# A change to a kernel

A Trainium2 kernel in raw Bass. Each change is traced through the code before it is run; then its result is given, and at the end why.

## The inputs

From the reference program:

~~~python
D_MODEL = 1024
BATCH = 1
SEQ = 1024
DEPTH = 2
GRID_W = 64
CTX_LEN = 256
N_BRANCH = 4
BR_WIDTH = 256
MLA_HEADS = 4
MLA_NOPE = 64
MLA_ROPE = 32
MLA_V = 64
MLA_Q_LORA = 256
MLA_KV_LORA = 128
GMLP_GROUPS = 4
GMLP_CHUNK = 128
DIFF_HEADS = 4
DIFF_D = 32
DN_HEADS = 4
DN_DK = 64
DN_DV = 64
DN_CONV = 3
DN_CHUNK = 64
Q_BLOCK = 128
ROPE_BASE = 10000.0
LN_EPS = 1e-6
DEEPNORM_ALPHA = (2 * DEPTH) ** 0.25
DEEPNORM_BETA = (8 * DEPTH) ** -0.25
MLA_COLS = MLA_Q_LORA + MLA_KV_LORA + MLA_ROPE
GMLP_COLS = 2 * BR_WIDTH
DIFF_COLS = 3 * DIFF_HEADS * 2 * DIFF_D
DN_COLS = 3 * BR_WIDTH + 4 * DN_HEADS
GATE_COLS = N_BRANCH * BR_WIDTH
IN_COLS = MLA_COLS + GMLP_COLS + DIFF_COLS + DN_COLS + GATE_COLS
IN_SPLITS = [MLA_COLS, MLA_COLS + GMLP_COLS, MLA_COLS + GMLP_COLS + DIFF_COLS,
             MLA_COLS + GMLP_COLS + DIFF_COLS + DN_COLS]
kernel_name = "hybrid_mla_gmlp_diff_deltanet_prefix"
~~~

The reference program's inputs, by name, type and shape:

~~~text
x: float32 [1, 1024, 1024]
c: float32 [1, 1024]
ctx: float32 [1, 256, 1024]
c_ctx: float32 [1024]
w_mod: float32 [2, 1024, 3072]
b_mod: float32 [2, 3072]
w_in: float32 [2, 1024, 3504]
mla_q_norm: float32 [2, 256]
mla_w_uq: float32 [2, 256, 384]
mla_kv_norm: float32 [2, 128]
mla_w_ukv: float32 [2, 128, 512]
gmlp_ln_g: float32 [2, 256]
gmlp_w_s: float32 [2, 4, 128, 128]
gmlp_b_s: float32 [2, 4, 128]
diff_lq1: float32 [2, 32]
diff_lk1: float32 [2, 32]
diff_lq2: float32 [2, 32]
diff_lk2: float32 [2, 32]
diff_norm_g: float32 [2, 64]
dn_conv_w: float32 [2, 3, 768]
dn_a_log: float32 [2, 2, 4]
dn_dt_bias: float32 [2, 2, 4]
dn_norm_g: float32 [2, 64]
w_gate: float32 [2, 4, 1024, 1024]
w_branch: float32 [2, 4, 256, 1024]
w_out: float32 [2, 1024, 1024]
ln_g: float32 [2, 1024]
ln_b: float32 [2, 1024]
~~~

## The kernel

This version passes the check below. Parts that the changes do not touch are left out, as marked.

~~~python
from contextlib import ExitStack, contextmanager
import concourse.bass as bass
from concourse import mybir
F32 = mybir.dt.float32
F32R = mybir.dt.float32r
ALU = mybir.AluOpType
ACT = mybir.ActivationFunctionType
AX = mybir.AxisListType
ds = bass.ds
P = 128
D = 1024
KD = D // P
CTX, SEQ = 256, 1024
ROWS = CTX + SEQ
NT = ROWS // P
CT = CTX // P
DEPTH = 2
BR = 256
HEADS = 4
NOPE, ROPE = 64, 32
QK = NOPE + ROPE
HD = 64
MAPS = 2 * HEADS
EPS = 1e-6
ALPHA = (2 * DEPTH) ** 0.25
CHUNKS = [(0, CTX), (CTX, 512), (CTX + 512, 512)]
T_MLA, T_DIFF, T_DN, T_GATE = 0, 4, 8, 14
R_GMLP, R_DV, R_AB, R_COLS = 0, 512, 768, 784
V_BMOD, V_QN, V_KVN, V_CONV, V_COLS = 0, 24, 26, 27, 45
# ... lines 30 to 32 left out
class Tally:
    def __init__(self, sem, base=0, i=None, per=0):
        self.sem, self.base, self.i, self.per, self.k = sem, base, i, per, 0
    def did(self, ins):
        self.k += 1
        ins.then_inc(self.sem, 1)
# ... lines 39 to 46 left out
PHASES = []
@contextmanager
def phase(nc, *names):
    PHASES.append(names)
    sems = [nc.alloc_semaphore(f"{n}_{len(PHASES)}") for n in names]
    with nc.Block() as block:
        yield (block, *sems)
    nc.clear_and_free_semaphores(sems)
    nc.all_engine_barrier()
# ... lines 56 to 61 left out
class Dense:
    SLOTS = 4
    AHEAD = 2
    def __init__(self, nc, m, l, st):
# ... lines 66 to 70 left out
        sb = lambda n, s, d=F32: st.enter_context(nc.sbuf_tensor(f"{n}_ds{l}", s, d))
# ... lines 72 to 75 left out
        sems = [nc.alloc_semaphore(f"dense_{n}_{l}") for n in ("w_in", "high", "low", "made", "moved", "stored")]
        self.w_in, self.high, self.low, self.made, self.moved, self.stored = self.sems = sems
# ... lines 78 to 80 left out
    def free(self):
        assert self.q == self.total and self.chunk == self.units * len(self.chunks) and self.half == 2 * self.units
        self.nc.clear_and_free_semaphores(self.sems)
# ... lines 84 to 90 left out
    def bank(self, chunk):
        return self.banks[(chunk - self.start // KD) % len(self.banks)]
    def ready(self, point):
        low = self.start if self.end > self.start else 0
        limit = min(self.upto(point), max(low, self.end - 2 * KD))
        done = self.end == self.total and point is None
        return 2 * self.units if done else 2 * min(self.units, limit // self.per + self.AHEAD)
    def load(self, sp, point=None, most=None):
        want = min(2 * self.units, self.ready(point) + 1) if most is None else most
        while self.loaded < want:
            u, k = self.loaded // 2, self.loaded % 2 * 4
            m = self.m
            if self.loaded:
                sp.wait_ge(self.low, self.loaded)
            src = m.d_win[self.l, T_GATE + u][:, k:k + 4] if u < 8 else m.d_wmerge[self.l, u - 8][:, k:k + 4]
            sp.dma_start(self.raw[:], src).then_inc(self.w_in, 16)
            self.loaded += 1
    def tensor(self, pe, point=None):
        m, n = self.m, len(self.chunks)
        while self.q < self.upto(point):
# ... lines 111 to 115 left out
            if c == 0 and k % 4 == 0:
                pe.wait_ge(self.low, 2 * u + k // 4 + 1)
            s = (2 * u + k // 4) % self.SLOTS
            mm = split_products(pe, m.ps[:, self.bank(chunk), 0:width], self.wh[:, s, k % 4],
                                self.wl[:, s, k % 4], m.hh[:, k, at:at + width], m.hl[:, k, at:at + width],
# ... lines 121 to 124 left out
    def move(self, act, point=None):
        m, n = self.m, len(self.chunks)
        while (self.chunk + 1) * KD <= self.upto(point):
# ... lines 128 to 133 left out
            act.activation(self.out[:, 0:width], m.ps[:, self.bank(chunk), 0:width], ACT.Copy).then_inc(self.moved, 1)
            act.wait_ge(self.moved, chunk + 1)
            act.dma_start(m.d_raw[:, u, at:at + width], self.out[:, 0:width]).then_inc(self.stored, 16)
            self.chunk += 1
    def cut(self, pool, point=None, most=None):
        n = len(self.chunks)
        while self.half < (self.ready(point) if most is None else most):
            u, s = self.half // 2, self.half % self.SLOTS
            pool.wait_ge(self.w_in, 16 * (self.half + 1))
            if u >= self.AHEAD:
                pool.wait_ge(self.made, (u - self.AHEAD + 1) * n)
            pool.tensor_copy(self.wh[:, s], self.raw[:]).then_inc(self.high, 1)
# ... lines 146 to 305 stand in the diff
        w = sb("w", [P, 2, KD, P])
        wh = sb("wh", [P, 2, KD, P], F32R)
        wl = sb("wl", [P, 2, KD, P], F32R)
        n = len(chunks)
        ph = phase(nc, "w_in0", "w_in1", "w_high", "w_low", "made", "free_a", "free_d")
        with ph as (block, w_in0, w_in1, w_high, w_low, made, free_a, free_d):
            w_in = [w_in0, w_in1]
            per = [sum((s * n + c) % 2 == e for s in range(2) for c in range(n)) for e in range(2)]
            order = [(s, c) for s in range(2) for c in range(n)]
# ... lines 315 to 317 left out
            def _(sp):
                for s in range(2):
                    sp.dma_start(w[:, s], m.d_win[l, first + s]).then_inc(w_in[s], 16)
                if tiles > 2:
                    with sp.Fori(1, tiles // 2) as i:
                        for s in range(2):
                            sp.wait_ge(w_low, i * 2 + (s - 1))
                            sp.dma_start(w[:, s], m.d_win[l, i * 2 + (first + s)]).then_inc(w_in[s], 16)
            def moves(eng, e, copy):
                eng.sem_inc(free_a if e == 0 else free_d, per[e])
                def cut(i, s):
                    eng.wait_ge(w_in[s], i * 16 + 16)
                    if e == 0:
                        eng.wait_ge(made, i * (2 * n) + (s + 1) * n)
                        eng.activation(wh[:, s], w[:, s], ACT.Copy).then_inc(w_high, 1)
                    else:
                        eng.wait_ge(w_high, i * 2 + (s + 1))
                        eng.tensor_tensor(wl[:, s], w[:, s], wh[:, s].bitcast(F32), ALU.subtract).then_inc(w_low, 1)
                def body(i, last):
                    for s in range(2):
                        for c, (at, width) in enumerate(chunks):
                            if c == 1 and not (last and s == 1):
                                cut(i + s, 1 - s)
                            if (s * n + c) % 2 == e:
                                eng.wait_ge(made, i * (2 * n) + (2 * n + s * n + c + 1))
                                ins = copy(out[:, i * 2 + s, at:at + width], m.ps[:, s * n + c, 0:width])
                                ins.then_inc(free_a if e == 0 else free_d, 1)
# ... lines 345 to 350 left out
            def _(act):
                moves(act, 0, lambda o, i: act.activation(o, i, ACT.Copy))
            @block.vector
            def _(dve):
                moves(dve, 1, lambda o, i: dve.tensor_copy(o, i))
# ... lines 356 to 369 left out
def turn_out(nc, m, l, branch, y_rows, y_t, tiles, y_ready, turned, copied, stored):
    def tensor(pe):
        for n, t in enumerate(tiles):
# ... lines 373 to 377 left out
            mm.then_inc(turned, 1)
    def vector(dve, n, t):
        dve.wait_ge(turned, n + 1)
# ... lines 381 to 383 left out
        at = tiles[0] * P
# ... lines 385 to 388 left out
def gating_mlp(nc, m, l):
# ... lines 390 to 392 left out
    with ExitStack() as st:
        sb = lambda n, s, d=F32: st.enter_context(nc.sbuf_tensor(f"{n}_gm{l}", s, d))
# ... lines 395 to 402 left out
        stats = sb("stats", [P, NT, 6])
        mv = sb("mv", [P, NT, 2])
        std = sb("std", [P, NT])
        rstd = sb("rstd", [P, NT])
        ph = phase(nc, "w_in0", "w_in1", "w_in2", "small_in", "w_high", "w_low", "made", "gelu", "kept", "stat", "std_done",
                   "dve_step", "v_ready", "mixed", "y_ready", "turned", "copied", "stored")
        with ph as (block, w_in0, w_in1, w_in2, small_in, w_high, w_low, made, gelu, kept, stat, std_done,
                    dve_step, v_ready, mixed, y_ready, turned, copied, stored):
            w_in = [w_in0, w_in1, w_in2]
            turn, copy_turned, store = turn_out(nc, m, l, 1, lambda t: z[:, t, 1], y_t, tiles,
                                                y_ready, turned, copied, stored)
            @block.sync
            def _(sp):
                for k in range(KD):
                    if k >= 3:
                        sp.wait_ge(w_low, k - 2)
                    sp.dma_start(w[:, k % 3], m.d_winr[l, k]).then_inc(w_in[k % 3], 16)
                sp.dma_start(ws[:], m.d_ws[l]).then_inc(small_in, 16)
                sp.dma_start(bs[:], m.d_bs[l]).then_inc(small_in, 16)
                sp.dma_start(g[:], m.d_bvec[l:l + 1, B_GLN:B_GLN + BR].to_broadcast([P, BR])).then_inc(small_in, 16)
                fill.load(sp)
                store(sp)
# ... lines 425 to 438 left out
            def _(pool):
                fill.cut(pool)
# ... lines 441 to 469 left out
            def _(dve):
# ... lines 471 to 474 left out
                for t in range(NT):
# ... lines 476 to 478 left out
                    if t in tiles:
                        dve.wait_ge(gelu, t + 1 - tiles[0])
                        step.then(dve, dve.bn_stats(stats[:, t], z[:, t, 1]))
                        ins = dve.bn_aggr(mv[:, t], stats[:, t])
# ... lines 483 to 490 left out
                for n, t in enumerate(tiles):
                    dve.wait_ge(mixed, n + 1)
                    for h in range(HEADS):
                        part = slice(h * HD, (h + 1) * HD)
# ... lines 495 to 502 left out
        sb = lambda n, s, d=F32: st.enter_context(nc.sbuf_tensor(f"{n}_{name}{l}", s, d))
# ... lines 504 to 508 left out
        std = sb("std", [P, 2, 512])
# ... lines 510 to 513 left out
            def _(sp):
                fill.load(sp)
# ... lines 516 to 541 left out
            def _(act):
                for n, (grp, c) in enumerate(steps):
                    width = chunks[c][1]
                    act.wait_ge(summed, n + 1)
                    if n >= 2:
                        act.wait_ge(inverted, n - 1)
                    act.activation(std[:, n % 2, 0:width], m.ps[:, n % 2, 0:width], ACT.Sqrt, bias=m.eps[:, 0:1],
                                   scale=1.0 / mean(grp)).then_inc(rooted, 1)
                    fill.move(act, n)
                fill.move(act)
# ... lines 552 to 570 left out
        sb = lambda n, s, d=F32: st.enter_context(nc.sbuf_tensor(f"{n}_{name}{l}", s, d))
# ... lines 572 to 578 left out
            def _(sp):
                sp.dma_start(cos[:], m.d_rope).then_inc(table_in, 16)
                sp.dma_start(perm[:], m.d_const[:, C_PERM]).then_inc(table_in, 16)
                fill.load(sp)
# ... lines 583 to 595 left out
            def _(act):
                for n in range(len(steps)):
                    fill.move(act, n + 1)
                fill.move(act)
# ... lines 600 to 627 left out
        sb = lambda n, s, d=F32: st.enter_context(nc.sbuf_tensor(f"{n}_ex{l}", s, d))
# ... lines 629 to 631 left out
        for at, width in CHUNKS:
# ... lines 633 to 644 left out
        for n, (width, _, outs) in enumerate(jobs):
# ... lines 646 to 651 left out
            def _(sp):
                sp.dma_start(wq[:], m.d_wuq[l]).then_inc(w_in, 16)
                sp.dma_start(wkv[:], m.d_wukv[l]).then_inc(w_in, 16)
            @block.tensor
            def _(pe):
                pe.wait_ge(w_in, 32)
                for n, (width, pairs, _) in enumerate(jobs):
                    if n >= 6:
                        pe.wait_ge(moved_a, moved_of(0, n - 6))
                        pe.wait_ge(moved_d, moved_of(1, n - 6))
                    for a, (lhs, rhs) in enumerate(pairs):
                        mm = pe.matmul(m.ps[:, n % 6, 0:width], lhs, rhs, start=a == 0, stop=a == len(pairs) - 1)
                    mm.then_inc(made, 1)
            @block.scalar
            def _(act):
                for n, out, rows, width in moves[0]:
                    act.wait_ge(made, n + 1)
                    act.activation(out, m.ps[rows, n % 6, 0:width], ACT.Copy).then_inc(moved_a, 1)
            @block.vector
            def _(dve):
                for n, out, rows, width in moves[1]:
                    dve.wait_ge(made, n + 1)
                    dve.tensor_copy(out, m.ps[rows, n % 6, 0:width]).then_inc(moved_d, 1)
# ... lines 675 to 677 left out
        def _(act):
            for h in range(HEADS):
                act.activation(k[NOPE:QK, h], raw[0:ROPE, 3], ACT.Copy)
        @block.vector
        def _(dve):
            for h in range(HEADS):
                dve.tensor_copy(q[NOPE:QK, h], qr[h * ROPE:(h + 1) * ROPE, :])
# ... lines 685 to 697 left out
        sb = lambda n, s, d=F32: st.enter_context(nc.sbuf_tensor(f"{n}_{name}{l}_{t0}", s, d))
# ... lines 699 to 702 left out
        own = sb("own", [P, HEADS])
        by = sb("by", [P, 2 * P]) if maps == 1 else None
# ... lines 705 to 945 left out
        sb = lambda n, s, d=F32: st.enter_context(nc.sbuf_tensor(f"{n}_la{l}", s, d))
# ... lines 947 to 1002 left out
        def _(pe):
            pe.wait_ge(table_in, 32)
            for n, (x, c) in enumerate(steps):
                at, width = CHUNKS[c]
                if n >= 2:
                    pe.wait_ge(with_sin, n - 1)
                pe.matmul(m.ps[:, n % 2, 0:width], perm, x[:, at:at + width], start=True, stop=True).then_inc(swapped, 1)
                fill.tensor(pe, n + 1)
            fill.tensor(pe)
        @block.gpsimd
        def _(pool):
            pool.wait_ge(table_in, 32)
            for n, (x, c) in enumerate(steps):
                at, width = CHUNKS[c]
                if n >= 2:
                    pool.wait_ge(rotated, n - 1)
                pool.tensor_tensor(b[:, n % 2], x[:, at:at + width], cos[:, 0, at - CTX:at - CTX + width], ALU.mult
                                   ).then_inc(with_cos, 1)
                fill.cut(pool, n - 2)
            fill.cut(pool)
# ... lines 1023 to 1067 left out
        sb = lambda n, s, d=F32: st.enter_context(nc.sbuf_tensor(f"{n}_da{l}", s, d))
# ... lines 1069 to 1093 left out
        sb = lambda n, s, d=F32: st.enter_context(nc.sbuf_tensor(f"{n}_{name}{l}", s, d))
        gain = sb("gain", [P, 1])
        sq = sb("sq", [P, 2, 512])
        std = sb("std", [P, 2, 512])
# ... lines 1098 to 1112 left out
            def _(pool):
                for n, (j, at, width) in enumerate(steps):
                    if n >= 2:
                        pool.wait_ge(summed, n - 1)
                    x = y_t[:, j, at:at + width]
                    pool.tensor_tensor(sq[:, n % 2, 0:width], x, x, ALU.mult).then_inc(squared, 1)
                    fill.cut(pool, n - 2)
                fill.cut(pool)
# ... lines 1121 to 1138 left out
            def _(act):
                for n, (j, at, width) in enumerate(steps):
                    act.wait_ge(summed, n + 1)
                    if n >= 2:
                        act.wait_ge(inverted, n - 1)
                    act.activation(std[:, n % 2, 0:width], m.ps[:, n % 4, 0:width], ACT.Sqrt, scale=1.0 / HD,
                                   bias=m.eps[:, 0:1] if tot is None else 0.0).then_inc(rooted, 1)
                    fill.move(act, n)
                fill.move(act)
# ... lines 1148 to 1164 left out
def convolve(nc, m, l, qkv):
    with nc.sbuf_tensor(f"acc_cv{l}", [P, 2, ROWS], F32) as acc, phase(nc, "scaled", "convolved", "dve_step", "silu") as (
# ... lines 1167 to 1202 left out
        def _(pe):
            fill.tensor(pe)
        @block.gpsimd
        def _(pool):
            fill.cut(pool)
        @block.sync
        def _(sp):
            fill.load(sp)
# ... lines 1211 to 1213 left out
        def _(pe):
            for t in range(NT):
                if t >= 4:
                    pe.wait_ge(moved_d if t % 2 else moved_a, (t - 4) // 2 + 1)
                for j in range(4):
                    mm = pe.transpose(m.ps[:, t % 4, j * P:(j + 1) * P], qkv[:, 2 + j, t * P:(t + 1) * P], m.ident)
                mm.then_inc(turned, 1)
        @block.scalar
        def _(act):
            for t in range(0, NT, 2):
                act.wait_ge(turned, t + 1)
                act.activation(kv[:, t], m.ps[:, t % 4], ACT.Copy).then_inc(moved_a, 1)
        @block.vector
        def _(dve):
            for t in range(1, NT, 2):
                dve.wait_ge(turned, t + 1)
                dve.tensor_copy(kv[:, t], m.ps[:, t % 4]).then_inc(moved_d, 1)
# ... lines 1231 to 1234 left out
        sb = lambda n, s, d=F32: st.enter_context(nc.sbuf_tensor(f"{n}_dg{l}", s, d))
# ... lines 1236 to 1245 left out
        row_t = sb("rows", [NT * MAPS, 3, P])
# ... lines 1247 to 1252 left out
            def _(sp):
                sp.dma_start(vecs[:], m.d_bvec[l:l + 1, B_ALOG:B_ALOG + 16].to_broadcast([P, 16])).then_inc(loaded, 16)
                sp.dma_start(tri[:], m.d_const[:, C_TRIF:C_TRIF + 2]).then_inc(loaded, 16)
                fill.load(sp)
                sp.wait_ge(rows_copied, 1)
                sp.dma_start(m.d_rows.rearrange("a n c -> n a c"), row_t[:]).then_inc(rows_out, 16)
                sp.wait_ge(rows_out, 16)
# ... lines 1260 to 1307 left out
            def _(pool):
                fill.cut(pool)
# ... lines 1310 to 1321 left out
def delta_rule(nc, m, l, qkv, kv, o, g):
# ... lines 1323 to 1330 left out
    with ExitStack() as st:
        sb = lambda n, s, d=F32: st.enter_context(nc.sbuf_tensor(f"{n}_dr{l}", s, d))
        joins = sb("joins", [P, JOINS, P])
        pair = sb("pair", [P, 2, P])
        strict = sb("strict", [P, 2, P])
        inc = sb("inc", [P, 2, P])
        both = lambda n, shape: [sb(f"{n}{d}", shape) for d in range(2)]
        R = both("R", [P, 2, HEADS, P])
        A, TT = (both(n, [P, HEADS, P]) for n in ("A", "TT"))
        T = both("T", [P, 2, HEADS, HD])
# ... lines 1341 to 1343 left out
        S = both("S", [P, 2, 2, HD])
# ... lines 1345 to 1519 left out
                        mm.then_inc(sem["turned"][d], 1)
# ... lines 1521 to 1630 left out
                        act.wait_ge(sem["turned"][d], s + 1)
# ... lines 1632 to 1705 left out
                            dve.wait_ge(sem["turned"][d], s - 1)
# ... lines 1707 to 1774 left out
        sb = lambda n, s, d=F32: st.enter_context(nc.sbuf_tensor(f"{n}_dn{l}", s, d))
# ... lines 1776 to 1791 left out
    SLOTS = 3
# ... lines 1793 to 1795 left out
        sb = lambda n, s, d=F32: st.enter_context(nc.sbuf_tensor(f"{n}_ag{l}", s, d))
        gate = sb("gate", [P, SLOTS, 512])
        y = sb("y", [P, SLOTS, 512])
        with phase(nc, *[f"in{s}" for s in range(SLOTS)], "silu", "gated", "y_high", "y_low") as (block, *sems):
# ... lines 1800 to 1802 left out
            def _(sp):
                sp.wait_ge(fill.stored, 16 * 8 * len(fill.chunks))
                for n, (j, at, width) in enumerate(pieces):
                    if n >= SLOTS:
                        sp.wait_ge(y_low, n - SLOTS + 1)
                    sp.dma_start(gate[:, n % SLOTS, 0:width], m.d_raw[:, j, at:at + width]).then_inc(into[n % SLOTS], 16)
                    sp.dma_start(y[:, n % SLOTS, 0:width], m.d_y[:, j, at:at + width]).then_inc(into[n % SLOTS], 16)
                    fill.load(sp, n - SLOTS)
                fill.load(sp)
# ... lines 1812 to 1827 left out
                def low(n):
                    j, at, width = pieces[n]
                    dve.wait_ge(y_high, n + 1)
                    dve.tensor_tensor(yl[:, j, at:at + width], y[:, n % SLOTS, 0:width], yh[:, j, at:at + width].bitcast(F32),
                                      ALU.subtract).then_inc(y_low, 1)
# ... lines 1833 to 1840 left out
            def _(pe):
                fill.tensor(pe)
            @block.gpsimd
            def _(pool):
                fill.cut(pool)
def merge(nc, m, l):
# ... lines 1847 to 1849 left out
    with ExitStack() as st:
        sb = lambda n, s, d=F32: st.enter_context(nc.sbuf_tensor(f"{n}_mg{l}", s, d))
# ... lines 1852 to 1857 left out
        LOGITS, TERMS = 4, 2
# ... lines 1859 to 1863 left out
        with phase(nc, "w_in", "w_high", "w_low", "sigm", "branched", "multiplied", "added", "stored0", "stored1",
# ... lines 1865 to 1907 left out
                def cut(f):
                    act.wait_ge(w_in, 16 * (f + 1))
                    if f >= 2:
                        act.wait_ge(branched, (f - 1) * 4 * n_c)
                    act.activation(wh[:, f % 2], w[:], ACT.Copy).then_inc(w_high, 1)
# ... lines 1913 to 1936 left out
            def _(dve):
                def cut(f):
                    dve.wait_ge(w_high, f + 1)
                    dve.tensor_tensor(wl[:, f % 2], w[:], wh[:, f % 2].bitcast(F32), ALU.subtract).then_inc(w_low, 1)
                cut(0)
                for u, (f, b, n) in enumerate(products):
# ... lines 1943 to 1956 left out
                    if out_piece(u):
                        i, k, part = out_piece(u)
# ... lines 1959 to 1964 left out
            def _(pool):
                for u, (f, b, n) in enumerate(products):
# ... lines 1967 to 1973 left out
                    own = acc[:, f % 2, at:at + width]
                    pool.tensor_tensor(own, own, term[at_term % TERMS][:, 0:width], ALU.add).then_inc(added, 1)
def output(nc, m, l, out):
    tiles = range(0 if l < DEPTH - 1 else CT, NT)
    src = m.d_x if l == 0 else m.d_x1
    wo_h, wo_l = m.hh[:, :, 0:D], m.hl[:, :, 0:D]
    AHEAD = 4
    with ExitStack() as st:
        sb = lambda n, s, d=F32: st.enter_context(nc.sbuf_tensor(f"{n}_ou{l}", s, d))
# ... lines 1983 to 1989 left out
        stats = sb("stats", [P, NT, 2, 6])
        mv = sb("mv", [P, NT, 2])
        std = sb("std", [P, NT])
        rstd = sb("rstd", [P, NT])
        with phase(nc, "small_in", "a_high", "a_low", "made",
# ... lines 1995 to 1998 left out
            a_in, x_in, stored = rest[:AHEAD], rest[AHEAD:], [stored0, stored1]
# ... lines 2000 to 2004 left out
            def _(sp):
                def rows_in(n):
                    t = tiles[n]
                    sp.dma_start(acc[:, n % AHEAD], m.d_acc[:, :, t * P:(t + 1) * P]).then_inc(a_in[n % AHEAD], 16)
                    sp.dma_start(x[:, n % AHEAD], src[t * P:(t + 1) * P, :]).then_inc(x_in[n % AHEAD], 16)
                rows_in(0)
                rows_in(1)
                sp.dma_start(gate[:], m.d_gate.rearrange("(c t) p -> c (t p)", c=2).rearrange(
                    "(a c) n -> a c n", a=1).to_broadcast([P, 2, D])).then_inc(small_in, 16)
                sp.dma_start(lng[:], m.d_bvec[l:l + 1, 0:2 * D].rearrange("a (c n) -> a c n", c=2
                                                                          ).to_broadcast([P, 2, D])).then_inc(small_in, 16)
# ... lines 2016 to 2028 left out
            def _(act):
                def high(n):
# ... lines 2031 to 2033 left out
                    act.activation(ah[:, n % 2], acc[:, n % AHEAD], ACT.Copy).then_inc(a_high, 1)
                high(0)
                for n, t in enumerate(tiles):
                    if n >= 1:
                        high(n)
                    if n >= 1:
                        act.wait_ge(var_done, n)
                        act.activation(std[:, n - 1:n], mv[:, n - 1, 1:2], ACT.Sqrt, bias=m.eps[:, 0:1]
                                       ).then_inc(std_done, 1)
                n = len(tiles)
                act.wait_ge(var_done, n)
                act.activation(std[:, n - 1:n], mv[:, n - 1, 1:2], ACT.Sqrt, bias=m.eps[:, 0:1]).then_inc(std_done, 1)
# ... lines 2046 to 2058 left out
            def _(dve):
                step = Tally(dve_step)
                then = lambda ins: step.then(dve, ins)
                def low(n):
                    dve.wait_ge(a_high, n + 1)
                    dve.tensor_tensor(al[:, n % 2], acc[:, n % AHEAD], ah[:, n % 2].bitcast(F32), ALU.subtract
                                      ).then_inc(a_low, 1)
                low(0)
                dve.wait_ge(small_in, 32)
                for n, t in enumerate(tiles):
# ... lines 2069 to 2073 left out
                    dve.wait_ge(x_in[n % AHEAD], 16 * (n // AHEAD + 1))
# ... lines 2075 to 2079 left out
                    ins = dve.scalar_tensor_tensor(out=r[:, s], in0=x[:, n % AHEAD], scalar=ALPHA, in1=r[:, s], op0=ALU.mult,
                                                   op1=ALU.add)
                    ins.then_inc(used, 1)
                    dve.wait_ge(used, n + 1)
                    for j in range(2):
                        ins = dve.bn_stats(stats[:, n, j], r[:, s, 512 * j:512 * j + 512])
                    then(ins)
                    dve.bn_aggr(mv[:, n], stats[:, n]).then_inc(var_done, 1)
                    dve.wait_ge(std_done, n + 1)
# ... lines 2089 to 2091 left out
                    dve.tensor_tensor(r[:, s], r[:, s], lng[:, 1], ALU.add).then_inc(row_done, 1)
def build(nc, d_x, d_c, d_const, d_rope, d_vec, d_bvec, d_wmod, d_win, d_winr, d_ws, d_bs, d_wuq, d_wukv,
          d_wmerge, d_wout, out, kind="Internal"):
    m = Mem()
    m.d_x, m.cvec, m.d_const, m.d_rope, m.d_vec, m.d_bvec, m.d_wmod = d_x, d_c, d_const, d_rope, d_vec, d_bvec, d_wmod
    m.d_win, m.d_winr, m.d_ws, m.d_bs, m.d_wuq, m.d_wukv = d_win, d_winr, d_ws, d_bs, d_wuq, d_wukv
    m.d_wmerge, m.d_wout = d_wmerge, d_wout
    m.d_x1 = nc.dram_tensor("x1", [ROWS, D], F32, kind=kind).ap()
    m.d_gate = nc.dram_tensor("gate_rows", [16, P], F32, kind=kind).ap()
# ... lines 2101 to 2103 left out
    m.d_qk = nc.dram_tensor("turned_qk", [P, 4, ROWS], F32, kind=kind).ap()
    m.d_acc = nc.dram_tensor("merged", [P, KD, ROWS], F32, kind=kind).ap()
    with ExitStack() as st:
        sb = lambda n, s, d=F32: st.enter_context(nc.sbuf_tensor(n, s, d))
        m.ps = st.enter_context(nc.psum_tensor("ps", [P, 8, 512], F32))
        const = sb("const", [P, 3, P])
        m.ident, m.ones, m.blocks = const[:, 0], const[:, 1], const[:, 2]
        m.eps = sb("eps", [P, 1])
        m.vec = sb("vec", [P, V_COLS])
        m.shift = sb("shift", [P, KD, 2])
        m.scale = sb("scale", [P, KD, 2])
        m.gate_c = sb("gate_c", [P, 16])
        m.dv = sb("dv", [P, NT, BR])
        m.ab = sb("ab", [P, NT, 16])
        m.hh = sb("hh", [P, KD, ROWS], F32R)
        m.hl = sb("hl", [P, KD, ROWS], F32R)
        with phase(nc, "loaded") as (block, loaded):
            @block.sync
            def _(sp):
                sp.dma_start(const[:, 0:2], d_const[:, C_ID:C_ID + 2]).then_inc(loaded, 16)
                sp.dma_start(const[:, 2], d_const[:, C_BLK]).then_inc(loaded, 16)
                sp.wait_ge(loaded, 32)
            @block.vector
# ... lines 2127 to 2136 stand in the diff
                delta_net(nc, m, l)
                merge(nc, m, l)
                m.dense.free()
            output(nc, m, l, out)
        return m
def layouts(x, c, ctx, c_ctx, w_mod, b_mod, w_in, mla_q_norm, mla_w_uq, mla_kv_norm, mla_w_ukv, gmlp_ln_g, gmlp_w_s,
            gmlp_b_s, diff_lq1, diff_lk1, diff_lq2, diff_lk2, diff_norm_g, dn_conv_w, dn_a_log, dn_dt_bias, dn_norm_g,
            w_gate, w_branch, w_out, ln_g, ln_b):
    import numpy as np
    L = DEPTH
    A = np.asarray
    w_in, w_mod, w_gate, w_branch = A(w_in), A(w_mod), A(w_gate), A(w_branch)
    def blocks(w):
        n, k, c = w.shape
        return np.ascontiguousarray(w.reshape(n, k // P, P, c // P, P).transpose(0, 3, 2, 1, 4))
    def columns(v):
        return v.reshape(L, -1, P).transpose(0, 2, 1)
    dn0 = 416 + 512 + 768
    zero = np.zeros((L, D, P - ROPE), np.float32)
    w_t = np.concatenate([w_in[:, :, 0:416], zero, w_in[:, :, 928:928 + 512], w_in[:, :, dn0:dn0 + 768],
                          w_in[:, :, dn0 + 784:]], axis=2)
    w_r = np.concatenate([w_in[:, :, 416:928], w_in[:, :, 928 + 512:928 + 768],
                          w_in[:, :, dn0 + 768:dn0 + 784]], axis=2)
    uq = A(mla_w_uq).reshape(L, 2, P, HEADS, QK)
    uq = np.concatenate([uq[..., NOPE:].reshape(L, 2, P, HEADS * ROPE), uq[..., :NOPE].reshape(L, 2, P, HEADS * NOPE)],
                        axis=3).transpose(0, 2, 1, 3)
    ukv = A(mla_w_ukv).reshape(L, P, HEADS, 2, HD).transpose(0, 1, 3, 2, 4).reshape(L, P, 2 * HEADS * HD)
    gate_t = np.stack([blocks(w_gate[:, b]) for b in range(4)], axis=2)
    branch_t = np.stack([blocks(w_branch[:, b]) for b in range(4)], axis=2)
    merge_t = np.concatenate([gate_t, branch_t], axis=4).reshape(L, KD * 4, P, KD + 2, P)
    pad = np.zeros((L, 2, P, KD + 2, P), np.float32)
    conv = A(dn_conv_w).reshape(L, 3, 6, P).transpose(0, 3, 1, 2).reshape(L, P, 18)
    vec = np.concatenate([columns(A(b_mod)), columns(A(mla_q_norm)), columns(A(mla_kv_norm)), conv], axis=2)
    bvec = np.concatenate([A(ln_g), A(ln_b), A(gmlp_ln_g), A(diff_norm_g), A(dn_norm_g), A(diff_lq1), A(diff_lk1),
                           A(diff_lq2), A(diff_lk2), A(dn_a_log).reshape(L, 8), A(dn_dt_bias).reshape(L, 8)], axis=1)
# ... lines 2172 to 2179 left out
    for v in range(JOINS + 1):
        b = 1 << v
        joins = (i // (2 * b) == j // (2 * b)) & (i // b % 2 == 1) & (j // b % 2 == 0)
        for d in range(2):
            if v == 0:
                const[C_PAIR + d] = joins.T if d == 0 else joins
            else:
                own = joins if d == 0 else joins.T
                const[C_JOIN + v - 1, :, d * HD:(d + 1) * HD] = np.concatenate([own[:HD, :HD], own[HD:, HD:]])
    for d in range(2):
        const[C_STRICT + d] = (i < j) if d == 0 else (i > j)
    at = np.arange(SEQ, dtype=np.float32)
    line, col = np.floor(at / 64).astype(np.float32), at % 64
    freq = (np.float32(10000.0) ** (-np.arange(0, 16, 2, dtype=np.float32) / np.float32(16))).astype(np.float32)
    angle = np.concatenate([np.tile(freq[:, None] * line[None], (2, 1)), np.tile(freq[:, None] * col[None], (2, 1))])
    sign = np.where(np.arange(32) % 16 < 8, -1.0, 1.0).astype(np.float32)[:, None]
    rope = np.stack([np.tile(np.cos(angle), (4, 1)), np.tile(np.sin(angle) * sign, (4, 1))], axis=1)
    f = lambda a: np.ascontiguousarray(a, dtype=np.float32)
# ... lines 2198 to 2204 stand in the diff
    }
def kernel(**inputs):
    import numpy as np
    import concourse.bacc as bacc
    from concourse.bass_utils import run_bass_kernel_spmd
    nc = bacc.Bacc("TRN2", target_bir_lowering=False, num_devices=1)
    arrays = layouts(**inputs)
    aps = {n: nc.dram_tensor(f"in_{n}", list(a.shape), mybir.dt.from_np(a.dtype), kind="ExternalInput").ap()
           for n, a in arrays.items()}
    out = nc.dram_tensor("out_x", [SEQ, D], F32, kind="ExternalOutput").ap()
    build(nc, out=out, **aps)
    r = run_bass_kernel_spmd(nc, [{f"in_{n}": a for n, a in arrays.items()}], core_ids=[0])
    return r.results[0]["out_x"].reshape(1, SEQ, D)
~~~

## The check

Each version is built for the chip and then run in the instruction-level simulator with its race detector on. The run must end, and the outputs must be finite and agree with the reference within bounds. A version can fail by a data race, a semaphore race, a deadlock, NaN or inf, wrong values, a read of memory that it has not written, or a refusal by the build. The simulator fills memory that was never written with NaN and refuses most reads of bytes that still belong to an earlier tile.

## Change 1, to the kernel above

~~~diff
--- before.py
+++ after.py
@@ -146,160 +146,176 @@
             pool.wait_ge(self.high, self.half + 1)
             pool.tensor_tensor(self.wl[:, s], self.raw[:], self.wh[:, s].bitcast(F32), ALU.subtract).then_inc(self.low, 1)
             self.half += 1
-def modulation(nc, m, l):
-    TOGETHER = 4
-    LOADS = 24 // TOGETHER
+def modulated_rows(nc, m, l):
+    RING, GROUPS, PAIR = 3, 3, 2 * P
+    GATE_SUMS, ON_DVE = 4, 6
+    ON_ACT = KD - ON_DVE
+    src = m.d_x if l == 0 else m.d_x1
+    n_pairs = NT // 2
     with ExitStack() as st:
-        sb = lambda n, s, d=F32: st.enter_context(nc.sbuf_tensor(f"{n}_mod{l}", s, d))
-        w = sb("w", [P, 24, KD, P])
+        sb = lambda n, s, d=F32: st.enter_context(nc.sbuf_tensor(f"{n}_mr{l}", s, d))
+        x = sb("x", [P, NT, D])
+        w = sb("w", [P, RING, GROUPS, 2, 512])
+        h = sb("h", [P, 2, KD, PAIR])
         c = sb("c", [P, KD, 2])
-        sc = sb("sc", [P, KD, 2])
+        sc = sb("sc", [P, KD, 32])
+        rows = h[0:32 * GROUPS, 1].rearrange("p k c -> p (k c)")[:, 0:D].rearrange("p (b c) -> p b c", b=2)
         gt = sb("gt", [16, P])
-        rows = sb("rows", [2, LOADS, TOGETHER * P])
-        ph = phase(nc, "c_in", "silu", "rows_made", "rows_copied", "mod_done", "mod_added", "gate_t", "gate_copied", "gate_out",
-                   *[f"w_in{s}" for s in range(LOADS)])
-        with ph as (block, c_in, silu, rows_made, rows_copied, mod_done, mod_added, gate_t, gate_copied, gate_out, *w_in):
-            @block.sync
-            def _(sp):
-                sp.dma_start(c[:], m.cvec).then_inc(c_in, 16)
-                sp.dma_start(m.vec[:], m.d_vec[l]).then_inc(c_in, 16)
-                for s in range(LOADS):
-                    own = slice(s * TOGETHER, (s + 1) * TOGETHER)
-                    sp.dma_start(w[:, own], m.d_wmod[l, own].rearrange("t p k c -> p t k c")).then_inc(w_in[s], 16)
-                sp.wait_ge(gate_copied, 1)
-                sp.dma_start(m.d_gate, gt[:]).then_inc(gate_out, 16)
-                sp.wait_ge(gate_out, 16)
-            @block.scalar
-            def _(act):
-                act.wait_ge(c_in, 32)
-                act.activation(sc[:], c[:], ACT.Silu).then_inc(silu, 1)
-            @block.tensor
-            def _(pe):
-                pe.wait_ge(silu, 1)
-                def turn(s):
-                    pe.wait_ge(rows_copied, s + 1)
-                    for t in range(TOGETHER):
-                        at = 2 * (s * TOGETHER + t)
-                        mm = pe.transpose(m.ps[:, 7, at:at + 2], rows[:, s, t * P:(t + 1) * P], m.ident[0:2, 0:2])
-                    return mm
-                for s in range(LOADS):
-                    pe.wait_ge(w_in[s], 16)
-                    for k in range(KD):
-                        mm = pe.matmul(m.ps[0:2, s, :], sc[:, k], w[:, s * TOGETHER:(s + 1) * TOGETHER, k],
-                                       start=k == 0, stop=k == KD - 1)
-                    mm.then_inc(rows_made, 1)
-                    if s > 0:
-                        turn(s - 1)
-                mm = turn(LOADS - 1)
-                mm.then_inc(mod_done, 1)
-                pe.wait_ge(mod_added, 1)
-                pe.transpose(m.ps[0:16, 1, 0:P], m.gate_c[:], m.ident).then_inc(gate_t, 1)
-            @block.vector
-            def _(dve):
-                dve.wait_ge(c_in, 32)
-                for s in range(LOADS):
-                    dve.wait_ge(rows_made, s + 1)
-                    dve.tensor_copy(rows[:, s], m.ps[0:2, s, :]).then_inc(rows_copied, 1)
-                dve.wait_ge(mod_done, 1)
-                mod = m.ps[:, 7, 0:48].rearrange("p (t c) -> p t c", c=2)
-                bias = m.vec[:, V_BMOD:V_BMOD + 24].rearrange("p (t a) -> p t a", a=1)
-                dve.tensor_tensor(m.gate_c[:].rearrange("p (c t) -> p t c", c=2), mod[:, 16:24],
-                                  bias[:, 16:24].to_broadcast([P, 8, 2]), ALU.add).then_inc(mod_added, 1)
-                dve.tensor_tensor(m.shift[:], mod[:, 0:8], bias[:, 0:8].to_broadcast([P, 8, 2]), ALU.add)
-                dve.scalar_tensor_tensor(out=m.scale[:], in0=mod[:, 8:16], scalar=1.0,
-                                         in1=bias[:, 8:16].to_broadcast([P, 8, 2]), op0=ALU.add, op1=ALU.add)
-                dve.wait_ge(gate_t, 1)
-                dve.tensor_copy(gt[:], m.ps[0:16, 1, 0:P]).then_inc(gate_copied, 1)
-def normalise_rows(nc, m, l):
-    SLOTS = 3
-    src = m.d_x if l == 0 else m.d_x1
-    with ExitStack() as st:
-        sb = lambda n, s, d=F32: st.enter_context(nc.sbuf_tensor(f"{n}_ln{l}", s, d))
-        x = sb("x", [P, SLOTS, D])
-        h = sb("h", [P, 2, KD, P])
         stats = sb("stats", [P, NT, 2, 6])
         mv = sb("mv", [P, NT, 2])
         std = sb("std", [P, NT])
         rstd = sb("rstd", [P, NT])
-        ph = phase(nc, *[f"x_in{s}" for s in range(SLOTS)], "var_done", "std_done", "dve_step", "xhat",
-                   "turned", "scaled_d", "scaled_a", "high", "low")
+        ph = phase(nc, "c_in", "vec_in", "zeroed", "silu", "sums_made", "sums_copied", "sums_turned", "mod_ready", "gate_added",
+                   "gate_turned", "gate_copied", "gate_out", "var_done", "std_done", "dve_step", "xhat", "turned",
+                   "scaled_d", "scaled_a", "high", "low_d", "low_p", "w_used", *[f"x_in{t}" for t in range(NT)],
+                   *[f"w_in{s}" for s in range(RING)])
         with ph as (block, *sems):
-            x_in = sems[:SLOTS]
-            var_done, std_done, dve_step, xhat, turned, scaled_d, scaled_a, high, low = sems[SLOTS:]
+            (c_in, vec_in, zeroed, silu, sums_made, sums_copied, sums_turned, mod_ready, gate_added, gate_turned, gate_copied,
+             gate_out, var_done, std_done, dve_step, xhat, turned, scaled_d, scaled_a, high, low_d, low_p, w_used) = sems[:23]
+            x_in, w_in = sems[23:23 + NT], sems[23 + NT:]
+            def bank(g, k):
+                return m.ps[:, 4 * (g % 2) + k // 2, k % 2 * PAIR:(k % 2 + 1) * PAIR]
+            def pair(t, g):
+                return t[:, :, g * PAIR:(g + 1) * PAIR]
             @block.sync
             def _(sp):
+                sp.dma_start(c[:], m.cvec).then_inc(c_in, 16)
+                sp.dma_start(m.vec[:], m.d_vec[l]).then_inc(vec_in, 16)
                 for t in range(NT):
-                    if t >= SLOTS:
-                        sp.wait_ge(turned, t - SLOTS + 1)
-                    sp.dma_start(x[:, t % SLOTS], src[t * P:(t + 1) * P, :]).then_inc(x_in[t % SLOTS], 16)
-                    if t in (2, 5, 7, 9):
+                    sp.dma_start(x[:, t], src[t * P:(t + 1) * P, :]).then_inc(x_in[t], 16)
+                for k in range(KD):
+                    if k >= RING:
+                        sp.wait_ge(w_used, k - RING + 1)
+                    sp.dma_start(w[:, k % RING], m.d_wmod[l, k].rearrange("p (g b c) -> p g b c", g=GROUPS, b=2)
+                                 ).then_inc(w_in[k % RING], 16)
+                    if k % 2 and m.dense.loaded < GATE_SUMS:
                         m.dense.load(sp, None, m.dense.loaded + 1)
                 m.dense.load(sp)
+                sp.wait_ge(gate_copied, 1)
+                sp.dma_start(m.d_gate, gt[:]).then_inc(gate_out, 16)
+                sp.wait_ge(gate_out, 16)
             @block.gpsimd
             def _(pool):
+                pool.memset(sc[:], 0.0).then_inc(zeroed, 1)
+                m.dense.cut(pool, None, GATE_SUMS)
+                for g in range(n_pairs):
+                    for n, (at, to) in enumerate(((0, 4), (4, ON_DVE))):
+                        pool.wait_ge(high, 2 * g + n + 1)
+                        pool.tensor_tensor(pair(m.hl, g)[:, at:to], h[:, g % 2, at:to], pair(m.hh, g)[:, at:to].bitcast(F32),
+                                           ALU.subtract).then_inc(low_p, 1)
+            @block.tensor
+            def _(pe):
+                def turn(g):
+                    pe.wait_ge(xhat, 2 * g + 2)
+                    if g == 1:
+                        pe.wait_ge(mod_ready, 1)
+                        pe.wait_ge(gate_copied, 1)
+                    if g >= 2:
+                        pe.wait_ge(scaled_d, ON_DVE * (g - 1))
+                        pe.wait_ge(scaled_a, ON_ACT * (g - 1))
+                    for k in range(KD):
+                        for t in range(2):
+                            mm = pe.transpose(bank(g, k)[:, t * P:(t + 1) * P], x[:, 2 * g + t, k * P:(k + 1) * P], m.ident)
+                        if k % 2:
+                            mm.then_inc(turned, 1)
+                turn(0)
+                pe.wait_ge(silu, 1)
+                for k in range(KD):
+                    pe.wait_ge(w_in[k % RING], 16 * (k // RING + 1))
+                    for b in range(2):
+                        for g in range(GROUPS):
+                            mm = pe.matmul(m.ps[32 * g:32 * g + 32, 6 + b], sc[:, k], w[:, k % RING, g, b],
+                                           start=k == 0, stop=k == KD - 1)
+                    mm.then_inc(w_used, 1)
+                for b in range(2):
+                    pe.wait_ge(sums_copied, b + 1)
+                    for s in range(4):
+                        mm = pe.transpose(m.ps[:, 4 + b, s * 32 * GROUPS:(s + 1) * 32 * GROUPS],
+                                          rows[:, b, s * P:(s + 1) * P], m.ident[0:32 * GROUPS, 0:32 * GROUPS])
+                mm.then_inc(sums_turned, 1)
+                pe.wait_ge(gate_added, 1)
+                pe.transpose(m.ps[0:16, 6, 0:P], m.gate_c[:], m.ident).then_inc(gate_turned, 1)
+                for g in range(1, n_pairs):
+                    turn(g)
+            @block.scalar
+            def _(act):
+                act.wait_ge(c_in, 16)
+                act.wait_ge(zeroed, 1)
+                act.activation(sc[:, :, 0:2], c[:], ACT.Silu).then_inc(silu, 1)
                 for t in range(NT):
-                    pool.wait_ge(high, t + 1)
-                    pool.tensor_tensor(m.hl[:, :, t * P:(t + 1) * P], h[:, t % 2],
-                                       m.hh[:, :, t * P:(t + 1) * P].bitcast(F32), ALU.subtract).then_inc(low, 1)
-                    if t in (1, 3, 5, 7):
-                        m.dense.cut(pool, None, m.dense.half + 1)
+                    act.wait_ge(var_done, t + 1)
+                    act.activation(std[:, t:t + 1], mv[:, t, 1:2], ACT.Sqrt, bias=m.eps[:, 0:1]).then_inc(std_done, 1)
+                act.wait_ge(mod_ready, 1)
+                for g in range(n_pairs):
+                    col = 0 if g >= CT // 2 else 1
+                    if g >= 2:
+                        act.wait_ge(low_d, g - 1)
+                    for k in range(ON_DVE, KD):
+                        act.wait_ge(turned, 4 * g + k // 2 + 1)
+                        act.activation(h[:, g % 2, k], bank(g, k), ACT.Identity, bias=m.shift[:, k, col:col + 1],
+                                       scale=m.scale[:, k, col:col + 1]).then_inc(scaled_a, 1)
+                    for n, done in enumerate((4, ON_DVE)):
+                        act.wait_ge(scaled_d, ON_DVE * g + done)
+                        if n:
+                            act.wait_ge(scaled_a, ON_ACT * (g + 1))
+                        act.activation(pair(m.hh, g)[:, 4 * n:4 * n + 4], h[:, g % 2, 4 * n:4 * n + 4], ACT.Copy
+                                       ).then_inc(high, 1)
             @block.vector
             def _(dve):
                 step = Tally(dve_step)
-                def part(t):
-                    dve.wait_ge(turned, t + 1)
-                    if t >= 2:
-                        dve.wait_ge(high, t - 1)
-                        dve.wait_ge(low, t - 1)
-                    g = 0 if t >= CT else 1
-                    for k in range(4):
-                        ins = dve.tensor_scalar(h[:, t % 2, k], m.ps[:, 2 * (t % 2), k * P:(k + 1) * P],
-                                                m.scale[:, k, g:g + 1], m.shift[:, k, g:g + 1], ALU.mult, ALU.add)
-                    ins.then_inc(scaled_d, 1)
-                for t in range(NT):
-                    xs = x[:, t % SLOTS]
-                    dve.wait_ge(x_in[t % SLOTS], 16 * (t // SLOTS + 1))
+                def stat(t):
+                    dve.wait_ge(x_in[t], 16)
                     for j in range(2):
-                        ins = dve.bn_stats(stats[:, t, j], xs[:, 512 * j:512 * j + 512])
+                        ins = dve.bn_stats(stats[:, t, j], x[:, t, 512 * j:512 * j + 512])
                     step.then(dve, ins)
                     dve.bn_aggr(mv[:, t], stats[:, t]).then_inc(var_done, 1)
+                def unit(t):
                     dve.wait_ge(std_done, t + 1)
                     step.then(dve, dve.reciprocal(rstd[:, t:t + 1], std[:, t:t + 1]))
-                    dve.tensor_scalar(xs, xs, mv[:, t, 0:1], rstd[:, t:t + 1], ALU.subtract, ALU.mult).then_inc(xhat, 1)
-                    if t >= 1:
-                        part(t - 1)
-                part(NT - 1)
-            @block.tensor
-            def _(pe):
+                    dve.tensor_scalar(x[:, t], x[:, t], mv[:, t, 0:1], rstd[:, t:t + 1], ALU.subtract, ALU.mult
+                                      ).then_inc(xhat, 1)
                 for t in range(NT):
-                    pe.wait_ge(xhat, t + 1)
-                    if t >= 2:
-                        pe.wait_ge(scaled_d, t - 1)
-                        pe.wait_ge(scaled_a, t - 1)
-                    for k in range(KD):
-                        mm = pe.transpose(m.ps[:, 2 * (t % 2) + k // 4, (k % 4) * P:(k % 4 + 1) * P],
-                                          x[:, t % SLOTS, k * P:(k + 1) * P], m.ident)
-                    mm.then_inc(turned, 1)
-            @block.scalar
-            def _(act):
-                def part(t):
-                    act.wait_ge(turned, t + 1)
-                    if t >= 2:
-                        act.wait_ge(low, t - 1)
-                    g = 0 if t >= CT else 1
-                    for k in range(4, KD):
-                        ins = act.activation(h[:, t % 2, k], m.ps[:, 2 * (t % 2) + 1, (k - 4) * P:(k - 3) * P],
-                                             ACT.Identity, bias=m.shift[:, k, g:g + 1], scale=m.scale[:, k, g:g + 1])
-                    ins.then_inc(scaled_a, 1)
-                    act.wait_ge(scaled_a, t + 1)
-                    act.wait_ge(scaled_d, t + 1)
-                    act.activation(m.hh[:, :, t * P:(t + 1) * P], h[:, t % 2], ACT.Copy).then_inc(high, 1)
-                for t in range(NT):
-                    act.wait_ge(var_done, t + 1)
-                    act.activation(std[:, t:t + 1], mv[:, t, 1:2], ACT.Sqrt, bias=m.eps[:, 0:1]).then_inc(std_done, 1)
-                    if t >= 1:
-                        part(t - 1)
-                part(NT - 1)
+                    stat(t)
+                    if t:
+                        unit(t - 1)
+                unit(NT - 1)
+                dve.wait_ge(w_used, KD)
+                for b in range(2):
+                    dve.tensor_copy(rows[:, b], m.ps[0:32 * GROUPS, 6 + b]).then_inc(sums_copied, 1)
+                dve.wait_ge(sums_turned, 1)
+                dve.wait_ge(vec_in, 16)
+                sums = m.ps[:, 4:6, 0:4 * 32 * GROUPS].rearrange("p b (s g r) -> p g b s r", s=4, g=GROUPS)
+                by = lambda v: v.rearrange("p (b s a) -> p b s a", b=2, a=1).to_broadcast([P, 2, 4, 2])
+                bias = [by(m.vec[:, V_BMOD + 8 * g:V_BMOD + 8 * g + 8]) for g in range(GROUPS)]
+                turns = lambda t: t[:].rearrange("p (b s) c -> p b s c", b=2)
+                for b in range(2):
+                    dve.tensor_tensor(turns(m.shift)[:, b], sums[:, 0, b, :, 0:2], bias[0][:, b], ALU.add)
+                    ins = dve.scalar_tensor_tensor(out=turns(m.scale)[:, b], in0=sums[:, 1, b, :, 0:2], scalar=1.0,
+                                                   in1=bias[1][:, b], op0=ALU.add, op1=ALU.add)
+                ins.then_inc(mod_ready, 1)
+                for b in range(2):
+                    ins = dve.tensor_tensor(m.gate_c[:].rearrange("p (c b s) -> p b s c", c=2, b=2)[:, b],
+                                            sums[:, 2, b, :, 0:2], bias[2][:, b], ALU.add)
+                ins.then_inc(gate_added, 1)
+                dve.wait_ge(mod_ready, 1)
+                def low(g):
+                    dve.wait_ge(high, 2 * g + 2)
+                    dve.tensor_tensor(pair(m.hl, g)[:, ON_DVE:], h[:, g % 2, ON_DVE:], pair(m.hh, g)[:, ON_DVE:].bitcast(F32),
+                                      ALU.subtract).then_inc(low_d, 1)
+                for g in range(n_pairs):
+                    col = 0 if g >= CT // 2 else 1
+                    for k in range(ON_DVE):
+                        dve.wait_ge(turned, 4 * g + k // 2 + 1)
+                        if k == 0 and g >= 2:
+                            dve.wait_ge(low_p, 2 * (g - 1))
+                        dve.tensor_scalar(h[:, g % 2, k], bank(g, k), m.scale[:, k, col:col + 1], m.shift[:, k, col:col + 1],
+                                          ALU.mult, ALU.add).then_inc(scaled_d, 1)
+                        if g == 0 and k == 3:
+                            dve.wait_ge(gate_turned, 1)
+                            dve.tensor_copy(gt[:], m.ps[0:16, 6, 0:P]).then_inc(gate_copied, 1)
+                        if g and k == 3:
+                            low(g - 1)
+                low(n_pairs - 1)
 def project(nc, m, l, first, tiles, out, chunks, name):
     with ExitStack() as st:
         sb = lambda n, s, d=F32: st.enter_context(nc.sbuf_tensor(f"{n}_{name}{l}", s, d))
@@ -2127,10 +2143,9 @@
             def _(dve):
                 dve.memset(m.eps[:], EPS)
         for l in range(DEPTH):
-            modulation(nc, m, l)
             with ExitStack() as layer:
                 m.dense = Dense(nc, m, l, layer)
-                normalise_rows(nc, m, l)
+                modulated_rows(nc, m, l)
                 gating_mlp(nc, m, l)
                 latent_attention(nc, m, l)
                 differential_attention(nc, m, l)
@@ -2198,7 +2213,7 @@
     cv = np.stack([A(c)[0], A(c_ctx)], axis=1).reshape(KD, P, 2).transpose(1, 0, 2)
     return {
         "d_x": f(np.concatenate([A(ctx)[0], A(x)[0]], axis=0)), "d_c": f(cv), "d_const": f(const.transpose(1, 0, 2)),
-        "d_rope": f(rope), "d_vec": f(vec), "d_bvec": f(bvec), "d_wmod": f(blocks(w_mod)), "d_win": f(blocks(w_t)),
+        "d_rope": f(rope), "d_vec": f(vec), "d_bvec": f(bvec), "d_wmod": f(w_mod.reshape(L, KD, P, 3 * D)), "d_win": f(blocks(w_t)),
         "d_winr": f(w_r.reshape(L, KD, P, R_COLS)), "d_ws": f(A(gmlp_w_s).transpose(0, 3, 1, 2)),
         "d_bs": f(A(gmlp_b_s).transpose(0, 2, 1)), "d_wuq": f(uq), "d_wukv": f(ukv),
         "d_wmerge": f(np.concatenate([merge_t, pad], axis=1)), "d_wout": f(A(w_out).reshape(L, KD, P, D)),
~~~

### Trace

1. The hunks, in order.
 - Hunk 1 merges `modulation` and `normalise_rows` into `modulated_rows`. New tiles: `x` with ten slots, `w` with a ring of 3, `h` in pairs of 256 columns, `sc` widened to 32 columns, and `rows` as a view of `h` slot 1. PSUM: pairs alternate over banks 0-3 and 4-7, weight sums use 6 and 7, turned sums 4 and 5, the gate turn 6. There are 36 semaphores, with `low` split into `low_d` and `low_p`.
 - Hunk 2 drops the call to `modulation`; `Dense` now exists during the modulation.
 - Hunk 3 gives `d_wmod` the shape [L, 8, 128, 3072].

2. Does it fit? In bytes per partition, `x` 40960, `w` 3·3·2·512·4 = 36864, `h` 16384, `c` 64, `sc` 1024, `gt` 512, `stats` 480, `mv` 80, `std` and `rstd` 80: 96448. The build-wide tiles are `hh` and `hl` 81920, `dv` 10240, `ab` 640, `const` 1536, `vec` 180, `eps` 4, and `shift`, `scale`, `gate_c` 192: 94712. Together that is 191160. The `Dense` declarations are left out. Their uses suggest `raw` 2048, `wh` and `wl` 8192 each and `out` 2048, so 20480 and a total of 211640. The Trainium skill's SBUF page gives about 208 KiB usable. About 1,200 bytes remain, and padding of the small tiles costs around 100. It fits by this estimate, though part of it is inferred.

3. Does the semaphore tuple unpack? The names from `c_in` to `w_used` count 23, in the same order on both sides, then 10 for `x_in` and 3 for `w_in`. `sums_made` is never used, which harms nothing.

4. Do the weight indices agree? Row d of `w_mod` is k·128 + p, matching `cv` reshaped to (KD, P, 2). Column n splits as (g, b, c) with c of 512. The matmul puts [32g + r, bank 6 + b, c]; r of 0 and 1 are the two conditions, and the rest are zero because `pool.memset(sc[:], 0.0)` precedes Silu through `zeroed`. The transposes write bank 4 + b at column s·96 + 32g + r, and `"p b (s g r) -> p g b s r"` reads exactly that. Tile t is 4b + s, so `turns` and `"p (c b s) -> p b s c"` land on the old layout, and the bias slices at 0, 8 and 16 match shift, scale and gate. Operand shapes are [P, 4, 2] on all sides.

5. Can the three accumulation groups disturb each other? For each k the order is b, then g, with `start=k == 0`. Bank 6 holds three open groups, in partitions 0-31, 32-63 and 64-95. The skill's PSUM page says `first_mm` clears bits over the bank on the quadrants written, so groups in different quadrants are independent. M is a full 32, so no stale partition is left.

6. Is the ring of `w` ordered? For k = 3 SP waits for `w_used` ≥ 1 before refilling slot 0; for k = 7, `w_used` ≥ 5 before slot 1. PE waits for 16·(k // 3 + 1): 16 at k = 0, 32 at k = 3 and 48 at k = 7 on slot 1. Each semaphore has one DMA in flight, since the refill follows PE's use of the previous one.

7. Can SP and Pool wait on each other? SP loads dense halves at k = 1, 3, 5 and 7; the second waits for `low` ≥ 1. Pool runs memset, then `cut(pool, None, 4)`, needing only `w_in` of `Dense` at 16 to 64 and its own `high`; u is 0 or 1, below `AHEAD`, so `made` is not awaited. The final `m.dense.load(sp)` starts with 4 loaded and 4 cut, the same state that the removed schedule left. The lines of `upto` are left out, but `load` can then wait only for `low`, which Pool produces as far as 4.

8. Is `rows` safe inside `h`? Its 1024 columns cover k 0..3 of slot 1 on partitions 0-95. DVE copies after `w_used` ≥ 8, PE reads after `sums_copied` 1 and 2, and DVE first writes `h` slot 1 at g = 1, beyond `sums_turned`. ACT's writes to k 6 and 7 lie elsewhere. No stale bytes are read: each k of `h` is rewritten before `high` reads it.

9. Bank conflicts: `turn(0)` writes banks 0-3 while the sums use 4-7. The gate transpose into bank 6 follows `sums_copied` ≥ 2 and `gate_added`. `turn(1)` into 4-7 waits for `mod_ready` and `gate_copied`; DVE's last read of 4 and 5 was closed by `gate_added`, and of 6 by `gate_copied`. Within a pair, DVE takes k 0..5, banks 0-2 of the half, and ACT k 6 and 7, bank 3. `turned` rises once both k of a bank are written: for g = 2, k = 3, the wait is 10, which is the bank's last transpose. No engine pair meets in one bank.

10. Do bank and `h` reuse hold for later pairs? At g = 2 PE waits for `scaled_d` ≥ 6 and `scaled_a` ≥ 2, the whole of pair 0; at g = 4, 18 and 6. DVE rewrites `h` k 0..5 at g = 2 after `low_p` ≥ 2; Pool's second subtraction of pair 0 itself followed `high` ≥ 2, so ACT has read too. ACT rewrites k 6 and 7 after `low_d` ≥ 1, DVE's `low(0)`. `high` for k 4..7 awaits `scaled_d` ≥ 6g + 6 and `scaled_a` ≥ 2g + 2. All writers and readers are joined.

11. Is there a cycle? DVE at g = 0, k = 3 waits for `gate_turned`, which PE issues before `turn(1)` and which needs `gate_added`, earlier on DVE. DVE at g = 1, k = 3 runs `low(0)`, needing `high` ≥ 2; ACT needs `scaled_d` 6, already given, and `turned` 4. At g = 4 `low(3)` needs `high` 8; ACT at g = 3 needs `low_d` ≥ 2, which DVE gave at g = 2. The tail `low(4)` needs `high` 10, with all 30 of `scaled_d` issued. ACT's Sqrt loop depends on DVE's `bn_aggr`, and `unit(t - 1)` follows `stat(t)`, so that chain advances too.

12. DVE dependencies: `unit` passes the reciprocal through `step.then` before using `rstd`, and `mv` through `var_done` and `std_done`. `dve.wait_ge(mod_ready, 1)` precedes the use of `scale` and `shift` on DVE, and ACT has the same wait. The increment sits on the last of four instructions; the skill's PSUM page describes the VectorE queue as strict FIFO. `m.vec` is covered by `vec_in`. GpSimd touches only SBUF.

13. Weighing: the tightest new thing is SBUF, closed by the sum with about 1,200 bytes to spare. The riskiest new access is PE's `turn(1)` into banks 4-7, closed by `pe.wait_ge(gate_copied, 1)` beside `mod_ready`. No fault appears in the printed lines, and the forecast is that the version passes.

Verdict before the run: it passes the check (chance of passing: 82 in 100).

### Result

The version passed the check. It also gave the right result on a Trainium2 chip.

## Why change 1 passed

A near version failed with a data race:

~~~text
PsumBankConflict: PSUM bank conflict (core 0): DVE READ(ps) and the earlier PE WRITE(ps) both use PSUM bank 4, partitions 0-31, and nothing orders them: the earlier instruction is PE instruction #77 and engine DVE is only synchronized with PE instructions through #75.
Prior Instruction I-257 :  PE Matmult out=[dt.float32@ps_set+2432:[[4096, 128], [1, 128]]] in=[dt.float32@const_set:[[384, 128], [1, 128]], dt.float32@x_mr0_set+3200:[[10240, 128], [1, 128]]] start_tensor_calc=True stop_tensor_calc=True is_transpose=True tile_size=(128, 128) tile_position=(0, 0)  update:S[turned_2]++1
[cut]
~~~

From that version to this one:

~~~diff
--- before.py
+++ after.py
@@ -217,5 +217,6 @@
                         for t in range(2):
                             mm = pe.transpose(bank(g, k)[:, t * P:(t + 1) * P], x[:, 2 * g + t, k * P:(k + 1) * P], m.ident)
-                        mm.then_inc(turned, 1)
+                        if k % 2:
+                            mm.then_inc(turned, 1)
                 turn(0)
                 pe.wait_ge(silu, 1)
@@ -251,5 +252,5 @@
                         act.wait_ge(low_d, g - 1)
                     for k in range(ON_DVE, KD):
-                        act.wait_ge(turned, KD * g + k + 1)
+                        act.wait_ge(turned, 4 * g + k // 2 + 1)
                         act.activation(h[:, g % 2, k], bank(g, k), ACT.Identity, bias=m.shift[:, k, col:col + 1],
                                        scale=m.scale[:, k, col:col + 1]).then_inc(scaled_a, 1)
@@ -305,5 +306,5 @@
                     col = 0 if g >= CT // 2 else 1
                     for k in range(ON_DVE):
-                        dve.wait_ge(turned, KD * g + k + 1)
+                        dve.wait_ge(turned, 4 * g + k // 2 + 1)
                         if k == 0 and g >= 2:
                             dve.wait_ge(low_p, 2 * (g - 1))
~~~

The place most easily broken is the read of a bank while PE still fills it. `bank(g, k)` puts k and k + 1 of an even k into one bank through `k // 2`. The near version raised `turned` after every k, and DVE waited for `KD * g + k + 1`. At g = 1, k = 0 that is 9, which covers only the two transposes of k = 0.

The message's write fits the next transpose pair. `x_mr0_set+3200` is 3·1024 + 128, so t = 1 of pair 1 at k = 1; `ps_set+2432` is 4·512 + 384, the second half of bank 4. DVE's read of k = 0 was ordered only through PE #75, and #77 was still a writer of the bank.

The lines that prevent this are `if k % 2:` above `mm.then_inc(turned, 1)` and the wait `4 * g + k // 2 + 1`. For g = 1, k = 0 the wait is 5, given after k = 1, the bank's last transpose. ACT's k 6 and 7 share a bank in the same way; the printed part of the message does not name that pair.

The rule is that two engines must not touch one PSUM bank and quadrant unordered, even at disjoint columns. It comes from the message and the Trainium skill's PSUM page.

The trace in hindsight. The forecast was right. Step 9 decided it: "`turned` rises once both k of a bank are written" is the fact the near version lacked, and the wait of 10 at g = 2, k = 3 recounts. Step 13 ranked `turn(1)` against the earlier users of banks 4-7 as the riskiest access; that ordering also holds, but the near version broke inside a single pair instead. Step 2 estimated the left-out `Dense` tiles; the build settles that everything fits. Step 7 leaned on the left-out `upto`; the run settles that no hang follows. Step 12 took FIFO order to cover increments placed on the last of several DVE instructions; the passing simulator and chip runs are consistent with it.

To carry over. When transposes of two k share a PSUM bank and are consumed piecewise, check that every reader's wait reaches the last write into its bank, not only into its columns, or that the later write waits for the reader.
